# A change to a kernel

A Trainium2 kernel in raw Bass. Each change is traced through the code before it is run; then its result is given, and at the end why.

## The inputs

From the reference program:

~~~python
D_MODEL = 1024
BATCH = 1
SEQ = 512
DEPTH = 1
DEC_BATCH = 8
DEC_SEQ = 1
PAST_LEN = 2048
PAGE_SIZE = 128
ATT_HEADS = 8
ATT_HEAD_DIM = 64
ATT_WIDTH = ATT_HEADS * ATT_HEAD_DIM
MOBA_BLOCK = 256
MOBA_TOPK = 3
ATT_QUERY_CHUNK = 64
M_HEADS = 4
M_WIDTH = D_MODEL
M_V_DIM = M_WIDTH // M_HEADS
M_QK_DIM = M_V_DIM // 2
M_QK_WIDTH = M_HEADS * M_QK_DIM
M_CONV = 4
M_CHUNK = 64
NORM_EPS = 1e-6
NEG_SCORE = -1e30
COLUMN_WIDTHS = (ATT_WIDTH, ATT_WIDTH, ATT_WIDTH, ATT_WIDTH, 2 * M_QK_WIDTH, M_WIDTH, M_WIDTH, M_WIDTH,
                 2 * M_HEADS, D_MODEL, D_MODEL)
kernel_name = "moba_mlstm_gated_parallel_decoder_step"
F32 = jnp.float32
_drawn_inputs = setup_inputs
def setup_inputs(seed: int = 0) -> dict:
    key = jax.random.key(seed)
    ks = jax.random.split(key, 24)
    n_pages = PAST_LEN // PAGE_SIZE
    n_phys = (DEC_BATCH * n_pages * 5) // 4
    d_in = sum(COLUMN_WIDTHS)
    def nrm(k, shape, s=1.0):
        return s * jax.random.normal(k, shape, F32)
    page_table = jax.random.permutation(ks[0], n_phys)[:DEC_BATCH * n_pages]
    page_table = page_table.reshape(DEC_BATCH, n_pages).astype(jnp.int32)
    b_if = jnp.concatenate([nrm(ks[1], (DEPTH, M_HEADS), 0.1),
                            jnp.linspace(3.0, 6.0, M_HEADS, dtype=F32)[None] + nrm(ks[2], (DEPTH, M_HEADS), 0.1)],
                           axis=-1)
    return {
        "x_prompt": nrm(ks[3], (BATCH, SEQ, D_MODEL)),
        "x_sample": nrm(ks[4], (DEC_BATCH, DEC_SEQ, D_MODEL)),
        "cache_k": nrm(ks[5], (DEPTH, n_phys, PAGE_SIZE, ATT_HEADS, ATT_HEAD_DIM)),
        "cache_v": nrm(ks[6], (DEPTH, n_phys, PAGE_SIZE, ATT_HEADS, ATT_HEAD_DIM)),
        "state_C": nrm(ks[7], (DEPTH, DEC_BATCH, M_HEADS, M_V_DIM, M_QK_DIM)),
        "state_n": nrm(ks[8], (DEPTH, DEC_BATCH, M_HEADS, M_QK_DIM)),
        "state_m": nrm(ks[9], (DEPTH, DEC_BATCH, M_HEADS), 0.5),
        "state_conv": nrm(ks[10], (DEPTH, DEC_BATCH, M_CONV - 1, 2 * M_QK_WIDTH)),
        "page_table": page_table,
        "c_prompt": nrm(ks[11], (BATCH, D_MODEL)),
        "c_sample": nrm(ks[12], (DEC_BATCH, D_MODEL)),
        "w_ada": nrm(ks[13], (DEPTH, D_MODEL, 3 * D_MODEL), 0.5 * D_MODEL ** -0.5),
        "b_ada": nrm(ks[14], (DEPTH, 3 * D_MODEL), 0.02),
        "norm_g": 1.0 + nrm(ks[15], (DEPTH, D_MODEL), 0.05),
        "w_in": nrm(ks[16], (DEPTH, D_MODEL, d_in), D_MODEL ** -0.5),
        "b_if": b_if,
        "w_conv": nrm(ks[17], (DEPTH, M_CONV, 2 * M_QK_WIDTH), M_CONV ** -0.5),
        "b_conv": nrm(ks[18], (DEPTH, 2 * M_QK_WIDTH), 0.02),
        "m_norm_g": 1.0 + nrm(ks[19], (DEPTH, M_WIDTH), 0.05),
        "w_att": nrm(ks[20], (DEPTH, ATT_WIDTH, D_MODEL), ATT_WIDTH ** -0.5),
        "w_mlstm": nrm(ks[21], (DEPTH, M_WIDTH, D_MODEL), M_WIDTH ** -0.5),
        "w_out": nrm(ks[22], (DEPTH, D_MODEL, D_MODEL), D_MODEL ** -0.5),
        "final_g": 1.0 + nrm(ks[23], (D_MODEL,), 0.05),
    }
def setup_inputs(seed=0):
    import zlib
    import numpy as np
    out = dict(_drawn_inputs(seed))
    spreads = {}
    factors = {'cache_k': 8.0, 'cache_v': 8.0, 'm_norm_g': 8.0}
    for name, (base, spread) in spreads.items():
        noise = np.random.default_rng([zlib.crc32(name.encode()), seed]).standard_normal(out[name].shape)
        drawn = base * np.exp(spread * noise) if base else spread * noise
        out[name] = __import__('jax').numpy.asarray(drawn.astype(out[name].dtype))
    for name, factor in factors.items():
        out[name] = (out[name] * factor).astype(out[name].dtype)
    return out
~~~

## The kernel

This version passes the check below. Parts that the changes do not touch are left out, as marked.

~~~python
from contextlib import ExitStack
import concourse.bass as bass
from concourse import mybir
ALU = mybir.AluOpType
ACT = mybir.ActivationFunctionType
F32 = mybir.dt.float32
F32R = mybir.dt.float32r
I32 = mybir.dt.int32
AX = mybir.AxisListType.X
P = 128
D = 1024
KT = D // P
T = 512
TT = T // P
B = 8
NT = T + B
HALF = NT // 2
AH, DH = 8, 64
# ... lines 19 to 21 left out
MH, MQ, MV = 4, 128, 256
LOW = 32
SROWS, MROWS = LOW + B, LOW + MH
# ... lines 25 to 29 left out
SCALE = DH ** -0.5
KSCALE = MQ ** -0.5
# ... lines 32 to 34 left out
T_ATT, T_ML = 0, 16
T_GATE = T_ML + 32
T_WA = T_GATE + 16
T_WM = T_WA + 8
# ... lines 39 to 44 left out
class Chain:
    def __init__(self, eng, sem):
        self.eng, self.sem, self.base, self.k = eng, sem, 0, 0
    def __call__(self, ins):
        ins.then_inc(self.sem, 1)
        self.k += 1
        self.eng.wait_ge(self.sem, self.base + self.k)
    def loop(self, i, per):
        self.start = self.base + self.k
        self.base, self.k, self.per = self.start + i * per, 0, per
    def end(self, trips):
        assert self.k == self.per, (self.k, self.per)
        self.base, self.k = self.start + trips * self.per, 0
def decoder_step(nc, I, O):
# ... lines 59 to 71 left out
    with ExitStack() as ctx:
        names = set()
        def sb(name, shape, dt=F32):
            return ctx.enter_context(nc.sbuf_tensor("sb_" + name, shape, dt))
        def sem(name):
            assert name not in names
            names.add(name)
            return ctx.enter_context(nc.semaphore(name))
        ps = ctx.enter_context(nc.psum_tensor("ps", [P, 8, 512], F32))
# ... lines 81 to 84 left out
        ident = sb("ident", [P, P])
        ones = sb("ones", [P, P])
# ... lines 87 to 90 left out
        earlier = sb("earlier", [B, NBLK, NBLK])
# ... lines 92 to 99 left out
        hH = sb("hH", [P, KT, NT], F32R)
        hL = sb("hL", [P, KT, NT], F32R)
# ... lines 102 to 141 left out
        def work(n, shape=None, **kw):
            ap = arenaB[:, used[0]:used[0] + n]
            used[0] += n
            assert used[0] <= 11904, used
            return ap.rearrange(shape, **kw) if shape else ap
# ... lines 147 to 157 left out
        kN = work(TT * P, "p (j n) -> p j n", j=TT)
        prA = work(2 * TT * T, "p (e j n) -> p e j n", e=2, j=TT)
        pT = [[work(T - k * P) for k in range(TT)] for _ in range(2)]
        used[0] = 0
        pre = work(2 * (NT + 4), "p (e n) -> p e n", e=2)
        cacc = work(2 * T, "p (e n) -> p e n", e=2)
        qkc = work(2 * T, "p (e n) -> p e n", e=2)
        mvT = work(2 * NT, "p (u n) -> p u n", u=2)
# ... lines 166 to 175 stand in the diff
        sga = work(KT * NT, "p (k n) -> p k n", k=KT)
        sgm = work(KT * NT, "p (k n) -> p k n", k=KT)
        cS = work(2 * D, "p (s n) -> p s n", s=2)
        cW = (work(D), score)
        used[0] = 0
        oT = work(2 * NT, "p (s n) -> p s n", s=2)
        oS = work(2 * B, "p (s n) -> p s n", s=2)
# ... lines 183 to 193 left out
        ssq = work(5 * KT, "p (c j) -> p c j", c=KT)
# ... lines 195 to 197 left out
        G = sb("G", [P, 5, 2 * MH])
        gf = sb("gf", [P, 5, MH])
        lf = sb("lf", [P, 5, MH])
        bc = sb("bc", [P, TT, MH])
# ... lines 202 to 211 stand in the diff
        MR = sb("MR", [MROWS, T])
        m0 = sb("m0", [B, MH])
        gs = sb("gs", [B, 4, MH])
        aw = sb("aw", [B, 2, MH])
# ... lines 216 to 232 left out
        preN = scr[0:11, 512:1536]
        stT = sb("stT", [P, KT, 3 * B])
        cvS = sb("cvS", [P, KT, B])
        cvP = sb("cvP", [P, KT, B])
# ... lines 237 to 243 stand in the diff
        ksN = kqN[0:B, :].rearrange("p (a n) -> p a n", a=2)
        nN = qsN[0:B, :].rearrange("p (h n) -> p h n", h=MH)
        nT = scr[0:B, 0:512].rearrange("p (h n) -> p h n", h=MH)
        dS = sb("dS", [B, 3, MH])
# ... lines 248 to 253 left out
        ld_c, ld_vec, ld_small, ld_x = (sem(n) for n in ("ld_c", "ld_vec", "ld_small", "ld_x"))
        ld_st, ld_n, ld_xo = (sem(n) for n in ("ld_st", "ld_n", "ld_xo"))
        ld_ada = [sem(f"ld_ada{i}") for i in range(2)]
        ld_w = [sem(f"ld_w{i}") for i in range(4)]
        ld_page = [sem(f"ld_page{i}") for i in range(KV_SLOTS)]
        ld_C = [sem(f"ld_C{i}") for i in range(2)]
        hi_done = sem("hi_done")
        lo_done = sem("lo_done")
        z_half = sem("z_half")
        z_done = sem("z_done")
        z_free = sem("z_free")
        page_free = [sem(f"page_free{i}") for i in range(KV_SLOTS)]
        pair_free = [sem(f"pair_free{i}") for i in range(2)]
        pool_mult = sem("pool_mult")
        consts, ss_set, c_silu, c_T, v_col = (
            sem(n) for n in ("consts", "ss_set", "c_silu", "c_T", "v_col"))
        ada_used, ada_ev, t_mod, mod_rdy, x_sq, x_var, x_std, x_nrm = (
            sem(n) for n in ("ada_used", "ada_ev", "t_mod", "mod_rdy", "x_sq", "x_var", "x_std", "x_nrm"))
        t_x, xT_act, xT_dve = (sem(n) for n in ("t_x", "xT_act", "xT_dve"))
        h_dve, h_hi, h_lo, qp_ev, q_mm, q_ev, wif_zero = (
            sem(n) for n in ("h_dve", "h_hi", "h_lo", "qp_ev", "q_mm", "q_ev", "wif_zero"))
        gt_mm, gt_ev, g_mm, g_dve, g_act, g_pe, st_ev = (
            sem(n) for n in ("gt_mm", "gt_ev", "g_mm", "g_dve", "g_act", "g_pe", "st_ev"))
        selc_rdy, qbc_mm, qbc_rdy, qk_done, smx, sexp, rinv_rdy, pnorm, pt_mm, pt_ev, pt4_ev = (
            sem(n) for n in ("selc_rdy", "qbc_mm", "qbc_rdy", "qk_done", "smx", "sexp", "rinv_rdy", "pnorm", "pt_mm", "pt_ev",
                           "pt4_ev"))
# ... lines 280 to 287 stand in the diff
            sem(n) for n in ("pv_mm", "hn_ev", "rs1_rdy", "rs2_rdy", "norm_rdy", "cc_mm", "c_ev", "ht_mm", "ym_done", "v_one"))
        sam_pe, sam_dve, sam_act, abc_rdy = sem("sam_pe"), sem("sam_dve"), sem("sam_act"), sem("abc_rdy")
        mr_hi, mr_lo = sem("mr_hi"), sem("mr_lo")
        selg_rdy, kq_mm, cw_rdy, c_used, kq_used, cnew_rdy = (
            sem(n) for n in ("selg_rdy", "kq_mm", "cw_rdy", "c_used", "kq_used", "cnew_rdy"))
        fin_pe, fin_dve, fin_act, ya_rdy, ya_hi, ym_hi, ya_lo, ym_lo = (
            sem(n) for n in ("fin_pe", "fin_dve", "fin_act", "ya_rdy", "ya_hi", "ym_hi", "ya_lo", "ym_lo"))
        uu_rdy, u_hi, u_lo, ot_act, ot_rdy, ot_mm, y_acc, y_sq, y_var, y_std, y_rdy, y_gain, y_act, q_lo, kq_lo = (
            sem(n) for n in ("uu_rdy", "u_hi", "u_lo", "ot_act", "ot_rdy", "ot_mm", "y_acc", "y_sq", "y_var", "y_std", "y_rdy", "y_gain", "y_act",
                               "q_lo", "kq_lo"))
        st_k, st_v, st_misc, st_pre, st_c, st_y = (
            sem(n) for n in ("st_k", "st_v", "st_misc", "st_pre", "st_c", "st_y"))
        st_C = [sem(f"st_C{i}") for i in range(2)]
        dve_chain, act_chain, pool_chain = sem("dve_chain"), sem("act_chain"), sem("pool_chain")
# ... lines 302 to 305 left out
        def _(sp):
# ... lines 307 to 339 left out
            sp.dma_start(bif[:, :], I["b_if"][0:1].broadcast_to([P, 2 * MH])).then_inc(ld_small, 16)
# ... lines 341 to 376 left out
            def mlstm(h, following, hh):
                n = T_ML + 8 * h + 4
                for j in range(8):
                    tile(j, n + j, ml_tile(j + 4, h) if j < 4 else following(j - 4, hh))
                    if j < 2:
                        value_pages(j + 6, h - 1, False)
                    else:
                        value_pages(j - 2, h, False)
# ... lines 385 to 398 left out
            def states(e, t):
                sp.wait_ge(c_used, 2 * t + e + 1)
                sp.dma_start(cS[:, e].rearrange("p (u d) -> p u d", u=KT),
                             state_c[:, bass.ds(2 * t + e, 1)].rearrange("v o u d -> v (o u) d")).then_inc(ld_C[e], 16)
# ... lines 403 to 438 left out
        def _(pe):
            mm = nc.tensor.matmul
            tr = nc.tensor.transpose
            def ztile(j, n, xH, xL, ks=KT, part_ready=None, pages_of=None, parts=(0, 1)):
                s = j % 2
                for half in parts:
                    if half == 0:
                        pe.wait_ge(z_free, n + 1)
                    pe.wait_ge(lo_done, 2 * n + 9 + half)
                    for k in range(half * ks // 2, (half + 1) * ks // 2):
                        if part_ready:
                            pe.wait_ge(part_ready, 2 + k + (half if part_ready is h_lo else 1))
                        for w, xs_ in ((wH, (xH, xL)), (wL, (xH,))):
                            for x in xs_:
                                for a in range(2):
                                    last = mm(ps[:, 2 * s + a, 0:HALF], w[:, s, k, :], x[:, k, a * HALF:(a + 1) * HALF],
                                              start=(k == 0 and w is wH and x is xH), stop=(k == ks - 1 and w is wL))
                    if half == 0:
                        last.then_inc(z_half, 1)
                if pages_of is not None:
                    last = page_sums(pages_of, 2 * s + 1, HALF)
                if 1 in parts:
                    last.then_inc(z_done, 1)
# ... lines 462 to 504 left out
            tr(ps[:, 3, P:P + V_ROWS], vrow, ident[0:V_ROWS, 0:V_ROWS]).then_inc(t_x, 1)
# ... lines 506 to 513 left out
            pe.wait_ge(mod_rdy, 2)
# ... lines 515 to 527 left out
            pe.wait_ge(mod_rdy, 4)
# ... lines 529 to 561 left out
            def query_copy(e, t, bank):
                pe.wait_ge(selc_rdy, 2 * t + e + 1)
                mm(ps[:, bank, :], selc[:, e, :], qsr, start=True, stop=True).then_inc(qbc_mm, 1)
            def attention(t, before):
# ... lines 566 to 575 left out
                else:
# ... lines 577 to 579 left out
                    mm(ps[0:SROWS, 6, :], groupsum2, modp[:, 0, :], start=True, stop=True).then_inc(q_mm, 1)
                    pe.wait_ge(consts, 3)
                    pe.wait_ge(gt_ev, 1)
                    for j in range(TT + 1):
                        tok = slice(j * P, min((j + 1) * P, NT))
# ... lines 585 to 594 left out
                else:
                    pe.wait_ge(g_dve, 3)
# ... lines 597 to 599 left out
                    last.then_inc(g_pe, 1)
                pe.wait_ge(z_free, n + 4)
                qk(0, t)
                ztile(2, n + 2, hH, hL, parts=(0, 1) if before else (0,))
                if not before:
                    pe.wait_ge(g_dve, 4)
                    for j in range(TT):
                        last = tr(ps[0:MROWS, 7, j * P:(j + 1) * P], ec2[:, j, :], ident[:, :])
                    last.then_inc(g_pe, 1)
                    ztile(2, n + 2, hH, hL, parts=(1,))
# ... lines 610 to 616 stand in the diff
                for j in range(TT):
                    last = tr(ps[:, 7, j * P:(j + 1) * P], kT[:, j * P:(j + 1) * P], ident[:, :])
                last.then_inc(kn_mm, 1)
                ztile(3, n + 3, hH, hL, parts=(0, 1) if before else (1,))
                pe.wait_ge(kn_ev, t + 1)
                pe.wait_ge(z_free, n + 5)
                for j in range(TT):
                    last = tr(ps[:, 7, j * P:(j + 1) * P], vT[:, j * P:(j + 1) * P], ident[:, :])
# ... lines 625 to 630 left out
            attention(0, False)
            with pe.Fori(0, PAIRS - 1) as t:
                attention(t + 1, True)
            def spread_max(h):
                pe.wait_ge(selm_rdy, h + 1)
# ... lines 636 to 645 stand in the diff
                    ztile(3, n + 3, hH, hL)
# ... lines 647 to 658 stand in the diff
                    pe.wait_ge(sel_dve, 5)
                    mm(ps[:, 7, 128:192], ones[0:B * AH, :], dg64[:, :], start=True, stop=True).then_inc(sel_pe, 1)
                    pe.wait_ge(mx_read, 1)
                    spread_max(0)
                    ztile(2, n + 6, hH, hL)
# ... lines 664 to 708 stand in the diff
                last.then_inc(ht_mm, 1)
            ztile(0, T_ML, hH, hL)
            pe.wait_ge(pnorm, 2 * PAIRS)
            ptrans(1)
            ztile(1, T_ML + 1, hH, hL)
# ... lines 714 to 735 left out
            ztile(5, T_ML + 5, hH, hL)
            pe.wait_ge(ada_ev, 5)
            modulation(6, 6)
            pe.wait_ge(sel_dve, 3)
            mm(ps[:, 7, :], ones[0:B, :], pend.rearrange("p b n -> p (b n)"), start=True, stop=True).then_inc(sel_pe, 1)
            pe.wait_ge(ada_ev, 6)
# ... lines 742 to 749 stand in the diff
            pe.wait_ge(ym_done, 1 + MH)
            pe.wait_ge(sam_dve, 1)
            mm(ps[:, 7, 0:64], ones[0:B, :], dgS[:, :, :].rearrange("p b n -> p (b n)"), start=True, stop=True)\
                .then_inc(sam_pe, 1)
            for k in range(KT):
                last = tr(ps[0:11, 4 + k // 4, (k % 4) * P:(k % 4 + 1) * P], preS[:, k, :], ident[:, :])
# ... lines 756 to 776 left out
            page_sums(MH, 7, P).then_inc(ys_mm, 1)
            pe.wait_ge(sam_act, 3)
            pe.wait_ge(kq_lo, 1)
            def key_query(e, t):
                pe.wait_ge(selg_rdy, 2 * t + e + 1)
                pe.wait_ge(kq_used, 2 * t + e + 1)
                if e == 1:
                    pe.wait_ge(ys_ev, 1)
# ... lines 785 to 795 left out
            mm(ps[:, 7, 64:96], ones[0:B, :], dgS[:, :, 0:MH], start=True, stop=True).then_inc(sam_pe, 1)
# ... lines 797 to 808 left out
            pe.wait_ge(mod_rdy, 5)
# ... lines 810 to 819 left out
            def out_turn(s, j):
# ... lines 821 to 824 left out
                tr(ps[0:B, 5 + 2 * s, 0:P], oT[:, s, T:NT], ident[:, :]).then_inc(ot_mm, 1)
# ... lines 826 to 849 left out
            mm(ps[0:B, 5, :], groupsum[:, 0:B], groups, start=True, stop=True).then_inc(ot_mm, 1)
# ... lines 851 to 853 left out
        def _(act):
            chain = Chain(act, act_chain)
            f = nc.scalar.activation
            def high(j, n, quad, ks=KT, after_short=False):
                act.wait_ge(ld_w[j % 4], 16 * (quad + 1))
                for half, used in ((0, z_done if after_short else z_half), (1, z_done)):
                    part = slice(half * ks // 2, (half + 1) * ks // 2)
                    act.wait_ge(used, n + 1)
                    f(wH[:, j % 2, part], wraw[:, j % 4, part], ACT.Copy).then_inc(hi_done, 1)
            def leave(j, n, dst, func, last=None):
                act.wait_ge(z_done, n + 3)
                ins = f(halves(dst), zps(j % 2), func)
                if last is not None:
                    ins = f(last, ps[:, 2 * (j % 2) + 1, HALF - last.shape[-1]:HALF], func)
                ins.then_inc(z_free, 1)
# ... lines 869 to 871 left out
            def chunk(buf, i):
                return buf[:, bass.ds(i, 1), :].rearrange("p o n -> p (o n)")
# ... lines 874 to 889 left out
            f(cN, cN, ACT.Silu).then_inc(c_silu, 1)
# ... lines 891 to 910 left out
            def prompt_high(half):
# ... lines 912 to 914 left out
                for k in range(4 * half, 4 * half + 4):
                    if k % 2 == 0:
                        act.wait_ge(h_dve, 2 + k // 2 + half)
                    else:
                        act.wait_ge(mod_rdy, 2 * half + 2)
# ... lines 920 to 943 left out
            def gate_logs():
                act.wait_ge(g_dve, 2)
                chain(f(gf[:, :, :], gf[:, :, :], ACT.Exp))
                f(gf[:, :, :], gf[:, :, :], ACT.Ln, bias=1.0).then_inc(g_act, 1)
            def gate_exps():
                act.wait_ge(g_dve, 6)
# ... lines 950 to 955 stand in the diff
            def rows_out(dst, t):
                return dst.rearrange("o b (j p) h d -> p (o b j) (h d)", p=P)[:, :, bass.ds(t * P, P)]
            def weights(e, t):
                act.wait_ge(smx, 2 * t + e + 1)
                for q, b, c in ((3, 4, 0), (2, 5, 0), (0, 5, 384), (1, 6, 0)):
                    last = f(prA[:, e, q, 0:(q + 1) * P], ps[:, b, c:c + (q + 1) * P], ACT.Exp,
                             bias=nmx[:, e, q:q + 1], scale=SCALE, accum_out=rsum[:, e, q:q + 1])
                last.then_inc(sexp, 1)
            def normalise(e, t):
                act.wait_ge(rinv_rdy, 2 * t + e + 1)
                for q in range(TT):
                    last = f(prA[:, e, q, 0:(q + 1) * P], prA[:, e, q, 0:(q + 1) * P], ACT.Copy,
                             scale=rinv[:, e, q:q + 1])
# ... lines 969 to 987 left out
            def attention(t, before):
                n, quad = T_ATT + 4 * t, t
# ... lines 990 to 1057 left out
            f(MRr, MR[:, :], ACT.Copy).then_inc(mr_hi, 1)
            f(selm, rowsel[0:MROWS, 0, :], ACT.Copy).then_inc(selm_rdy, 1)
            for e in range(2):
                act.wait_ge(cv_rdy, e + 1)
                f(qkc[:, e, :], ps[:, 4 + e, :], ACT.Silu).then_inc(sg_rdy, 1)
# ... lines 1063 to 1068 left out
            leave(1, T_ML + 5, go[:, 1, :], ACT.Sigmoid, chunk(goS, 1))
            def choice_weights():
                act.wait_ge(sel_dve, 6)
                f(score, score, ACT.Exp, scale=SCALE)
                f(selfp[:, :, :], selfp[:, :, :], ACT.Exp, scale=SCALE).then_inc(sel_act, 1)
            def sums_leave(h, bank, col):
                return f(yaS[:, :, bass.ds(2 * h - 2, 2)].rearrange("p c e -> p e c"),
# ... lines 1076 to 1087 stand in the diff
            def mlstm(h, first):
                n, quad = T_ML + 8 * h, T_ML // 4 + 2 * h
                if first:
                    decays(h, True)
                else:
                    high(2, n + 2, quad)
# ... lines 1094 to 1101 left out
                    for e in range(2):
                        act.wait_ge(cv_rdy, 2 * h + e + 1)
                        f(qkc[:, e, :], ps[:, 4 + e, :], ACT.Silu).then_inc(sg_rdy, 1)
                    high(0, n + 4, quad + 1)
                    leave(0, n + 2, mvT[:, 0, :], ACT.Copy, chunk(vS, 2 * h))
                    high(1, n + 5, quad + 1)
# ... lines 1108 to 1120 stand in the diff
                for q in range(TT):
                    last = f(sqh[:, q, :], ps[:, 4 + q, 0:MV], ACT.Square, accum_out=ssm[:, q:q + 1])
                last.then_inc(hn_ev, 1)
                act.wait_ge(rs1_rdy, h + 1)
                f(dl[:, 1, :], dl[:, 3, :], ACT.Sqrt).then_inc(rs2_rdy, 1)
# ... lines 1126 to 1140 left out
                act.wait_ge(cc_mm, h + 1)
                act.wait_ge(st_c, 32 * h + 32)
                f(cout[:, 0:2 * P], ps[:, 7, 0:2 * P], ACT.Copy)
                f(cout[0:1, 2 * P:3 * P], ps[0:1, 7, 2 * P:3 * P], ACT.Copy).then_inc(c_ev, 1)
                act.wait_ge(c_ev, h + 2)
                act.dma_start(O["C_p"][0, 0].rearrange("h (u v) d -> v (h u) d", v=P)[:, bass.ds(2 * h, 2), :],
                              cout[:, 0:2 * P].rearrange("p (u d) -> p u d", u=2)).then_inc(st_c, 16)
# ... lines 1148 to 1156 stand in the diff
            act.wait_ge(sam_dve, 2)
            f(cvS2[:, :, 0:B], cvS[:, :, :], ACT.Silu)
            f(cvS2[:, :, LOW:LOW + B], cvS[:, :, :], ACT.Silu).then_inc(sam_act, 1)
            act.wait_ge(ym_done, 1 + MH)
            act.wait_ge(st_c, 32 * MH + 32)
            high(2, T_GATE + 2, T_GATE // 4)
# ... lines 1163 to 1181 left out
            act.wait_ge(ys_mm, 1)
            sums_leave(MH, 7, P).then_inc(ys_ev, 1)
# ... lines 1184 to 1191 left out
            with act.Fori(0, 3) as i:
                n, quad = T_GATE + 4 * i + 4, T_GATE // 4 + i + 1
# ... lines 1194 to 1214 left out
            with act.Fori(0, 2) as t:
                n, quad = T_WM + 4 * t, T_WM // 4 + t
# ... lines 1217 to 1250 left out
            def token_scale(i, var):
                act.wait_ge(y_var, var)
                f(yN[:, i, 0:D // 2], yN[:, i, 0:D // 2], ACT.Copy, scale=ssq[:, 5, i:i + 1]).then_inc(y_act, 1)
# ... lines 1254 to 1289 left out
        def _(pool):
            chain = Chain(pool, pool_chain)
            tt = nc.gpsimd.tensor_tensor
            def fill(ap, value, pattern, mult, op, other, base=0):
# ... lines 1294 to 1307 left out
            fill(ident[:, :], 0.0, [[-1, P]], 1, ALU.not_equal, 1.0).then_inc(consts, 1)
            nc.gpsimd.memset(cT, 0.0)
            chain(nc.gpsimd.memset(groupsum[:, :], 0.0))
            for g in range(4):
                chain(nc.gpsimd.affine_select(out=groupsum[:, :], in_=groupsum[:, :], compare_op=ALU.not_equal, fill=1.0,
                                              base=-32 * g, pattern=[[-1, 9]], channel_multiplier=1))
# ... lines 1314 to 1319 left out
            chain(nc.gpsimd.affine_select(out=rowsel[:, :, :], in_=rowsel[:, :, :], compare_op=ALU.not_equal, fill=1.0,
                                          base=-LOW, pattern=[[-1, B + 2], [0, P]], channel_multiplier=1))
# ... lines 1322 to 1332 left out
            for g in range(4):
                chain(nc.gpsimd.affine_select(out=own_head[:, :], in_=own_head[:, :], compare_op=ALU.not_equal, fill=1.0,
                                              base=-40 * g, pattern=[[-1, AH]], channel_multiplier=1))
# ... lines 1336 to 1358 left out
                    low(3, n + 7)
                    key_step(5, t)
            attention(0, True, False)
            with pool.Fori(0, PAIRS - 2) as t:
# ... lines 1363 to 1370 stand in the diff
                heads = page[:, s % 4, :].rearrange("p (g n) -> p g n", n=DH)
                tt(heads, heads, score[:, bass.ds((8 * h + s) * 32, 32)].unsqueeze(2).broadcast_to([P, 32, DH]),
                   ALU.mult).then_inc(pool_mult, 1)
            pool.wait_ge(ya_done, 1 + PAIRS)
            nc.gpsimd.memset(v1[:, :, MV:MV + 1], 1.0).then_inc(v_one, 1)
# ... lines 1376 to 1378 left out
            pool.wait_ge(w_exp, 1)
# ... lines 1380 to 1391 left out
            def mlstm(h, last):
                n = T_ML + 8 * h
                pool.wait_ge(w_exp, h + 1)
                low(0, n + 4)
                causal_weights(h)
                value_step(6, h - 1)
                for j in range(5, 12):
                    low(j % 4, n + j)
                    if j == 5:
                        value_step(7, h - 1)
                    elif j < 10 or not last:
                        value_step(j - 6, h)
# ... lines 1404 to 1409 left out
            tt(yaL[:, :, :], yaT, yaH[:, :, :].bitcast(F32), ALU.subtract).then_inc(ya_lo, 1)
            pool.wait_ge(abc_rdy, 1)
            def decayed_state(e, t):
# ... lines 1413 to 1415 left out
                tt(cW[e].rearrange("p (h n) -> p h n", h=MH), cS[:, e].rearrange("p (h n) -> p h n", h=MH),
                   abc[:, bass.ds(2 * t + e, 1), 0:MH].rearrange("p o h -> p (o h)").unsqueeze(2)
                   .broadcast_to([P, MH, 2 * MQ]), ALU.mult).then_inc(cw_rdy, 1)
# ... lines 1419 to 1443 left out
            with pool.Fori(0, 2) as t:
                n = T_WM + 4 * t
                for j in range(4):
# ... lines 1447 to 1449 left out
                    tt(uL[:, c, :], sgm[:, c, :], uH[:, c, :].bitcast(F32), ALU.subtract).then_inc(u_lo, 1)
# ... lines 1451 to 1456 left out
        def _(dve):
# ... lines 1458 to 1460 left out
            def over(ap, n):
                return ap.unsqueeze(len(ap.shape)).broadcast_to(list(ap.shape) + [n])
# ... lines 1463 to 1472 left out
            v.tensor_scalar(rstd[:, :], ss[:, :], 1.0 / D, EPS, ALU.mult, ALU.add).then_inc(x_var, 1)
# ... lines 1474 to 1497 left out
            def low_part(k, half):
                dve.wait_ge(h_hi, k + 2 + half)
                tt(hL[:, k, 0:T], xT[:, k, :], hH[:, k, 0:T].bitcast(F32), ALU.subtract).then_inc(h_lo, 1)
            def prompt_half(half, bank):
# ... lines 1502 to 1505 left out
                v.scalar_tensor_tensor(hscale[:, part, :], modT[:, 8 + 4 * half:12 + 4 * half, :], 1.0,
                                       over(vcol[:, V_G + 4 * half:V_G + 4 * half + 4], 9), ALU.add, ALU.mult).then_inc(mod_rdy, 2)
                dve.wait_ge(mod_rdy, 2 * half + 2)
                dve.wait_ge(xT_dve, 3)
                chain(tt(hS[:, part, 0:B], xsT[:, part], hscale[:, part, 0:B], ALU.mult))
                tt(hS[:, part, 0:B], hS[:, part, 0:B], modT[:, part, 0:B], ALU.add).then_inc(h_dve, 1)
                prompt_part(4 * half)
                dve.wait_ge(h_hi, 5 * half + 1)
                tt(hL[:, part, T:NT], hS[:, part, 0:B], hH[:, part, T:NT].bitcast(F32), ALU.subtract).then_inc(h_lo, 1)
# ... lines 1515 to 1521 left out
            def gates_in():
# ... lines 1523 to 1526 left out
                tt(G[0:B, TT, :], ps[0:B, 5, 32:40], bif[0:B, :], ALU.add).then_inc(g_dve, 1)
                dve.wait_ge(g_dve, 1)
                fg_ = G[:, :, MH:2 * MH]
                chain(v.tensor_scalar(gf[:, :, :], fg_, -1.0, None, ALU.mult))
                tt(gf[:, :, :], gf[:, :, :], fg_, ALU.min).then_inc(g_dve, 1)
                dve.wait_ge(q_ev, 1)
                rows = slice(LOW, SROWS)
                tt(qsr[rows], qsN[rows, :], qsr[rows].bitcast(F32), ALU.subtract).then_inc(q_lo, 1)
                dve.wait_ge(g_act, 1)
                v.scalar_tensor_tensor(lf[:, :, :], fg_, 0.0, gf[:, :, :], ALU.min, ALU.subtract).then_inc(g_dve, 1)
                dve.wait_ge(g_dve, 3)
            def gate_sums():
                dve.wait_ge(g_pe, 1)
                chain(v.tensor_copy(bc[:, :, :].rearrange("p j h -> p (j h)"), ps[:, 7, 0:16]))
                for dst in (ec[:, :, :], ec2[:, :, 0:MH], ec2[:, :, LOW:MROWS]):
                    last = tt(dst, G[:, 0:TT, 0:MH], bc[:, :, :], ALU.subtract)
                last.then_inc(g_dve, 1)
# ... lines 1544 to 1554 stand in the diff
                tt(aw[:, 1, :], G[0:B, TT, 0:MH], gs[:, 1, :], ALU.subtract).then_inc(g_dve, 1)
            def states_convolved():
                dve.wait_ge(st_ev, 1)
                st3 = stT[:, :, :].rearrange("p k (b j) -> p k b j", j=3)
                chain(tt(cvP[:, :, :], st3[:, :, :, 0], over(vcol[:, V_WC:V_WC + KT], B), ALU.mult))
                chain(tt(cvP[:, :, :], cvP[:, :, :], over(vcol[:, V_BC:V_BC + KT], B), ALU.add))
# ... lines 1561 to 1659 left out
            tt(MRr[LOW:MROWS], MR[LOW:MROWS, :], MRr[LOW:MROWS].bitcast(F32), ALU.subtract).then_inc(mr_lo, 1)
# ... lines 1661 to 1682 left out
            bias_added(slice(16, 24), 6, 0).then_inc(mod_rdy, 1)
# ... lines 1684 to 1688 left out
            v.tensor_scalar(dg64[:, :], ident[0:B * AH, 0:B * AH], mx64[:, 0:1], None, ALU.mult).then_inc(sel_dve, 1)
            dve.wait_ge(sel_pe, 6)
            chain(tt(mx3, ps[:, 7, 128:192].rearrange("p (b h) -> p b h", b=B), selfp[:, :, :], ALU.max))
            dve.sem_inc(mx_read, 1)
            tt(by_bh, by_bh, over(mx3, PAGES), ALU.subtract)
            tt(selfp[:, :, :], selfp[:, :, :], mx3, ALU.subtract).then_inc(sel_dve, 1)
            def choice_sums():
                dve.wait_ge(sel_act, 2)
                v.tensor_reduce(mx3, by_bh, AX, ALU.add).then_inc(sel_dve, 1)
            def choice_total():
                dve.wait_ge(sel_pe, 7)
                chain(tt(mx3, ps[:, 7, 256:320].rearrange("p (b h) -> p b h", b=B), selfp[:, :, :], ALU.add))
                dve.sem_inc(mx_read, 1)
# ... lines 1702 to 1705 left out
            def value_pair(s, h, first):
                e, half = s // 4, s % 4 // 2
                dve.wait_ge(pool_mult, 3 * PAIRS - 1 + 8 * h + s + 2)
                if half == 0:
                    v.tensor_reduce(vhalf, vpairs[0], AX, ALU.add).then_inc(pair_free[0], 1)
# ... lines 1711 to 1714 left out
                v.tensor_reduce(vacc[e], vpairs[1], AX, ALU.add).then_inc(pair_free[1], 1)
                dve.wait_ge(pair_free[1], 2 * h + e + 1)
                dve.sem_inc(vsum_rdy, 1)
            def norm(h):
# ... lines 1719 to 1728 left out
                v.tensor_scalar(dl[:, 3, :], var, 1.0 / MV, EPS, ALU.mult, ALU.add).then_inc(rs1_rdy, 1)
                dve.wait_ge(rs2_rdy, h + 1)
                chain(v.reciprocal(var, dl[:, 1, :]))
                tt(dl[:, 2, :], var, dl[:, 4, :], ALU.mult).then_inc(norm_rdy, 1)
            def samples_joined():
                dve.wait_ge(g_act, 3)
                awf = aw[:, :, :].rearrange("p a h -> p (a h)")
                tt(dgS[:, :, :], awf.unsqueeze(1).broadcast_to([B, B, 2 * MH]), over(ident[0:B, 0:B], 2 * MH), ALU.mult)\
                    .then_inc(sam_dve, 1)
                v.memset(cvS2, 0.0)
                chain(tt(cvS[:, :, :], cvS[:, :, :], cvP[:, :, :], ALU.add))
                dve.sem_inc(sam_dve, 1)
            def mlstm(h, first):
                n = T_ML + 8 * h
# ... lines 1743 to 1767 stand in the diff
                value_pair(0, h, first)
                if h == MH - 1:
                    samples_joined()
                dve.wait_ge(z_free, n + 10)
                dve.wait_ge(ht_mm, h + 1)
                for u in range(2):
                    last = v.scalar_tensor_tensor(ps[:, 4 + u, :], ps[:, 4 + u, :], vcol[:, bass.ds(2 * h + (V_MG + u), 1)],
                                                  go[:, u, 0:T], ALU.mult, ALU.mult)
                chain(last)
                tt(ymT[:, bass.ds(2 * h, 2), 0:T], ps[:, 4:6, :], gz[:, :, 0:T], ALU.mult).then_inc(ym_done, 1)
                value_pair(2, h, first)
# ... lines 1779 to 1805 left out
            tt(vacc[1].rearrange("p (h n) -> p h n", h=AH), ps[:, 6, :].rearrange("p (h n) -> p h n", h=AH),
               over(own_head[:, :], DH), ALU.mult).then_inc(vsum_rdy, 1)
# ... lines 1808 to 1813 left out
            dve.wait_ge(ys_ev, 1)
# ... lines 1815 to 1824 left out
            def new_state(e, t, leaving=None):
# ... lines 1826 to 1834 left out
                tt(cW[e], cW[e], cS[:, e], ALU.add).then_inc(cnew_rdy, 1)
# ... lines 1836 to 1841 left out
                v.tensor_reduce(Cq[:, :, bass.ds(2 * t + e, 1)].rearrange("p k o -> p (k o)"),
                                cS[:, e].rearrange("p (k n) -> p k n", k=KT), AX, ALU.add).then_inc(c_used, 1)
# ... lines 1844 to 1869 left out
            v.tensor_scalar(rmsS[:, :, :], rmsS[:, :, :], 1.0 / MV, EPS, ALU.mult, ALU.add).then_inc(fin_dve, 1)
# ... lines 1871 to 1875 left out
            tt(hL[:, 4:KT, 0:T], ymT[:, 4:KT, 0:T], hH[:, 4:KT, 0:T].bitcast(F32), ALU.subtract).then_inc(ym_lo, 1)
            attention_leaves(6)
            dve.wait_ge(ym_hi, 2)
            tt(hL[:, :, T:NT], ymT[:, :, T:NT], hH[:, :, T:NT].bitcast(F32), ALU.subtract).then_inc(ym_lo, 1)
# ... lines 1880 to 1893 left out
            def turned(j, count):
# ... lines 1895 to 1897 left out
                tt(xs2[:, col], xs2[:, col], ps[0:B, 5 + 2 * (j % 2), 0:P], ALU.add).then_inc(y_acc, 1)
            def wide_low(j):
                dve.wait_ge(ym_hi, 2 + j - 3)
                col = slice((j - 4) * P, (j - 3) * P)
                tt(hL[:, :, col], wraw[:, j % 4], hH[:, :, col].bitcast(F32), ALU.subtract).then_inc(kq_lo, 1)
# ... lines 1903 to 1975 left out
~~~

## The check

Each version is built for the chip and then run in the instruction-level simulator with its race detector on. The run must end, and the outputs must be finite and agree with the reference within bounds. A version can fail by a data race, a semaphore race, a deadlock, NaN or inf, wrong values, a read of memory that it has not written, or a refusal by the build. The simulator fills memory that was never written with NaN and refuses most reads of bytes that still belong to an earlier tile.

## Change 1, to the kernel above

~~~diff
--- before.py
+++ after.py
@@ -166,10 +166,11 @@
         v1 = work(TT * 257, "p (j n) -> p j n", j=TT)
         go = work(2 * NT, "p (u n) -> p u n", u=2)
         gz = work(2 * NT, "p (u n) -> p u n", u=2)
-        wtF = work(4 * 640)
+        wt = work(TT * P, "p (j n) -> p j n", j=TT)
+        qd = work(T - P)
         sqh = cacc[:, :, :].rearrange("p e n -> p (e n)").rearrange("p (q n) -> p q n", q=TT)
-        wt = wtF.rearrange("p (j n) -> p j n", n=640)
-        hn = wtF[:, 0:TT * 257].rearrange("p (j n) -> p j n", j=TT)
+        hn = sqh
+        Cs = work(TT * (MV + 1), "p (j n) -> p j n", j=TT)
         kw = work(TT * P, "p (j n) -> p j n", j=TT)
         cout = work(3 * P)
         used[0] = 0
@@ -202,10 +203,13 @@
         ec = sb("ec", [P, TT, MH])
         mt = sb("mt", [P, TT, MH])
         em = sb("em", [P, TT, MH])
+        Rb = sb("Rb", [P, TT, MH])
+        wa = sb("wa", [P, 2 * TT - 1, MH])
         scr = sb("scr", [P, 1536])
         eR = scr[0:MROWS, 0:T]
         groupsum2 = scr[:, 1024:1024 + SROWS]
         ec2 = scr[:, 1072:1072 + TT * MROWS].rearrange("p (j n) -> p j n", j=TT)
+        ends = scr[0:MH, 1216:1216 + TT * MH].rearrange("p (j n) -> p j n", j=TT)
         cvS2 = scr[:, 0:KT * SROWS].rearrange("p (k n) -> p k n", k=KT)
         gT = scr[:, 0:NT]
         wif = scr[:, 1280:1536].rearrange("p (k n) -> p k n", k=KT)
@@ -237,7 +241,6 @@
         vS = sb("vS", [P, KT, B])
         goS = sb("goS", [P, KT, B])
         gzS = sb("gzS", [P, KT, B])
-        wsc = sb("wsc", [P, TT])
         dl = sb("dl", [P, 5, TT])
         ssm = sb("ssm", [P, TT])
         kqN = sb("kqN", [SROWS, 2 * AW])
@@ -280,8 +283,8 @@
         kn_mm, kn_ev, vn_mm, vn_ev, pv_done, ya_done = (
             sem(n) for n in ("kn_mm", "kn_ev", "vn_mm", "vn_ev", "pv_done", "ya_done"))
         sel_pe, sel_dve, sel_act, mx_read = sem("sel_pe"), sem("sel_dve"), sem("sel_act"), sem("mx_read")
-        vsum_rdy, ys_mm, ys_ev, selm_rdy, mb_mm, w_exp, w_rdy, wsc_rdy = (
-            sem(n) for n in ("vsum_rdy", "ys_mm", "ys_ev", "selm_rdy", "mb_mm", "w_exp", "w_rdy", "wsc_rdy"))
+        vsum_rdy, ys_mm, ys_ev, selm_rdy, mb_mm, w_exp, w_rdy, k_mm, cs_rdy = (
+            sem(n) for n in ("vsum_rdy", "ys_mm", "ys_ev", "selm_rdy", "mb_mm", "w_exp", "w_rdy", "k_mm", "cs_rdy"))
         cv_rdy, sg_rdy, st_mm, vt_mm, vt_ev, mpt_rdy, kt_mm, kw_rdy = (
             sem(n) for n in ("cv_rdy", "sg_rdy", "st_mm", "vt_mm", "vt_ev", "mpt_rdy", "kt_mm", "kw_rdy"))
         pv_mm, hn_ev, rs1_rdy, rs2_rdy, norm_rdy, cc_mm, c_ev, ht_mm, ym_done, v_one = (
@@ -610,7 +613,7 @@
                     pe.wait_ge(g_dve, 5)
                     for j in range(TT):
                         last = tr(ps[:, 7, MH * j:MH * j + MH], MR[0:MH, j * P:(j + 1) * P], ident[0:MH, 0:MH])
-                    last.then_inc(g_pe, 1)
+                    mm(ps[:, 7, TT * MH:2 * TT * MH], ones[0:MH, :], ends, start=True, stop=True).then_inc(g_pe, 1)
                     ztile(3, n + 3, hH, hL, parts=(0,))
                     pe.wait_ge(g_dve, 6)
                 pe.wait_ge(ya_done, t + 1)
@@ -636,10 +639,11 @@
                 pe.wait_ge(c_ev, h + 1)
                 pe.wait_ge(mr_lo, 1)
                 mm(ps[:, 7, :], selm, MRr, start=True, stop=True).then_inc(mb_mm, 1)
-            def mlstm(h, first):
+            def mlstm(h, first, begun=False):
                 n = T_ML + 8 * h
                 if not first:
-                    ztile(0, n, hH, hL)
+                    if not begun:
+                        ztile(0, n, hH, hL)
                     ztile(1, n + 1, hH, hL)
                     spread_max(h)
                     ztile(2, n + 2, hH, hL)
@@ -647,12 +651,15 @@
                     pe.wait_ge(hn_ev, 2 * h + 1)
                 pe.wait_ge(sg_rdy, 2 * h + 2)
                 pe.wait_ge(ym_done, h + 1)
-                for k, b, c in ((0, 4, 0), (1, 5, 0), (3, 5, 384), (2, 6, 0)):
-                    if first and b == 6:
-                        pe.wait_ge(mod_rdy, 5)
-                    last = mm(ps[:, b, c:c + T - k * P], qkc[:, 1, k * P:(k + 1) * P], qkc[:, 0, k * P:T],
-                              start=True, stop=True)
+                for k in range(TT):
+                    tok = slice(k * P, (k + 1) * P)
+                    last = mm(ps[:, 4, tok], qkc[:, 1, tok], qkc[:, 0, tok], start=True, stop=True)
                 last.then_inc(st_mm, 1)
+                if first:
+                    pe.wait_ge(mod_rdy, 5)
+                for j in range(TT):
+                    last = tr(ps[:, 6, j * P:(j + 1) * P], qkc[:, 1, j * P:(j + 1) * P], ident[:, :])
+                last.then_inc(kt_mm, 1)
                 if first:
                     pe.wait_ge(sel_dve, 4)
                     tr(ps[0:B * AH, 7, 0:P], mxA[:, :], ident[:, :]).then_inc(sel_pe, 1)
@@ -664,45 +671,41 @@
                 pe.wait_ge(w_exp, h + 1)
                 pe.wait_ge(z_free, n + 6)
                 for u in range(2):
-                    if u == 1:
-                        pe.wait_ge(vt_ev, 2 * h + 1)
                     for j in range(TT):
-                        last = tr(ps[:, 7, j * P:(j + 1) * P], mvT[:, u, j * P:(j + 1) * P], ident[:, :])
+                        last = tr(ps[:, 7 - 2 * u, j * P:(j + 1) * P], mvT[:, u, j * P:(j + 1) * P], ident[:, :])
                     last.then_inc(vt_mm, 1)
-                    if not first:
-                        ztile(u, n + 4 + u, hH, hL)
                 if first:
-                    pe.wait_ge(vt_ev, 2)
+                    pe.wait_ge(vt_ev, 1)
                     pe.wait_ge(sel_dve, 7)
                     mm(ps[:, 7, 256:320], ones[:, :], mxA[:, :], start=True, stop=True).then_inc(sel_pe, 1)
-                pe.wait_ge(mpt_rdy, h + 1)
-                for j in range(TT):
-                    last = tr(ps[:, 6, j * P:(j + 1) * P], qkc[:, 1, j * P:(j + 1) * P], ident[:, :])
-                last.then_inc(kt_mm, 1)
+                else:
+                    ztile(0, n + 4, hH, hL)
                 pe.wait_ge(vt_ev, 2 * h + 2)
                 pe.wait_ge(v_one, 1)
-                if first:
-                    pe.wait_ge(mx_read, 2)
-                for q in (0, 1, 3, 2):
-                    if q == 2:
-                        pe.wait_ge(kw_rdy, h + 1)
-                    for k in range(q + 1):
-                        last = mm(ps[:, 4 + q, 0:MV + 1], wt[:, k, (q - k) * P:(q - k + 1) * P], v1[:, k, :],
-                                  start=(k == 0), stop=(k == q))
+                pe.wait_ge(mpt_rdy, h + 1)
+                pe.wait_ge(kw_rdy, h + 1)
+                for k in range(TT):
+                    if first and k == 3:
+                        pe.wait_ge(mx_read, 2)
+                    last = mm(ps[:, 4 + k, 0:MV + 1], kw[:, k, :], v1[:, k, :], start=True, stop=True)
+                last.then_inc(k_mm, 1)
+                if not first:
+                    ztile(1, n + 5, hH, hL)
+                pe.wait_ge(cs_rdy, h + 1)
+                for q in range(TT):
+                    last = mm(ps[:, 4 + q, 0:MV + 1], wt[:, q, :], v1[:, q, :], start=True, stop=(q == 0))
+                    if q > 0:
+                        last = mm(ps[:, 4 + q, 0:MV + 1], qd[:, (q - 1) * P:q * P], Cs[:, q - 1, :], start=False, stop=True)
                 last.then_inc(pv_mm, 1)
                 if not first:
                     ztile(2, n + 6, hH, hL)
                 ztile(3, n + 7, hH, hL, pages_of=None if first else h)
+                if first:
+                    ztile(0, n + 8, hH, hL)
                 pe.wait_ge(hn_ev, 2 * h + 3)
-                for u in range(3):
-                    for j in range(TT):
-                        if u < 2:
-                            last = mm(ps[:, 7, u * P:(u + 1) * P], v1[:, j, u * P:(u + 1) * P], kw[:, j, :],
-                                      start=(j == 0), stop=(j == TT - 1))
-                        else:
-                            last = mm(ps[0:1, 7, 2 * P:3 * P], ones[:, 0:1], kw[:, j, :],
-                                      start=(j == 0), stop=(j == TT - 1))
-                last.then_inc(cc_mm, 1)
+                for u in range(2):
+                    tr(ps[:, 7, u * P:(u + 1) * P], Cs[:, TT - 1, u * P:(u + 1) * P], ident[:, :])
+                tr(ps[0:1, 7, 2 * P:3 * P], Cs[:, TT - 1, MV:MV + 1], ident[:, :]).then_inc(cc_mm, 1)
                 for u in range(2):
                     for j in range(TT):
                         last = tr(ps[:, 4 + u, j * P:(j + 1) * P], hn[:, j, u * P:(u + 1) * P], ident[:, :])
@@ -742,8 +745,9 @@
             mod_turn(5, 1, 6, 0)
             mod_turn(6, 0, 6, 36)
             mlstm(0, True)
-            with pe.Fori(0, MH - 1) as h:
-                mlstm(h + 1, False)
+            mlstm(1, False, True)
+            with pe.Fori(0, MH - 2) as h:
+                mlstm(h + 2, False)
             ztile(0, T_GATE, hH, hL)
             ztile(1, T_GATE + 1, hH, hL)
             pe.wait_ge(c_ev, 1 + MH)
@@ -950,6 +954,7 @@
                 f(em[:, :, :], mt[:, :, :], ACT.Exp, scale=-1.0).then_inc(g_act, 1)
                 act.wait_ge(g_dve, 7)
                 f(aw[:, :, :], aw[:, :, :], ACT.Exp)
+                f(wa[:, :, :], wa[:, :, :], ACT.Exp)
                 f(gs[:, 2, :], gs[:, 1, :], ACT.Exp, scale=-1.0).then_inc(g_act, 1)
                 act.dma_start(O["m_s"][0], gs[:, 1, :]).then_inc(st_misc, 16)
                 act.dma_start(O["m_p"][0], mt[P - 1:P, TT - 1, :]).then_inc(st_misc, 16)
@@ -1076,12 +1081,12 @@
                          ps[:, bank, col:col + 2 * PAIRS].rearrange("p (e c) -> p e c", e=2), ACT.Copy)
             def decays(h, first):
                 act.wait_ge(mb_mm, h + 1)
-                chain(f(dl[:, 0, 0:1], ps[:, 7, T - 1:T], ACT.Copy, scale=-1.0))
-                f(wsc[:, :], ec[:, :, bass.ds(h, 1)].rearrange("p j o -> p (j o)"), ACT.Exp, bias=dl[:, 0, 0:1])\
-                    .then_inc(wsc_rdy, 1)
                 f(selm, chunk(rowsel[0:MROWS], h + 1), ACT.Copy).then_inc(selm_rdy, 1)
                 for k in range(TT):
-                    last = f(wt[:, k, 0:T - k * P], ps[:, 7, k * P:T], ACT.Exp, bias=ec[:, k, bass.ds(h, 1)], scale=-1.0)
+                    f(wt[:, k, :], ps[:, 7, k * P:(k + 1) * P], ACT.Exp, bias=ec[:, k, bass.ds(h, 1)], scale=-1.0)
+                for k in range(1, TT):
+                    last = f(qd[:, (k - 1) * P:k * P], ps[:, 7, k * P:(k + 1) * P], ACT.Exp, bias=Rb[:, k - 1, bass.ds(h, 1)],
+                             scale=-1.0)
                 last.then_inc(w_exp, 1)
                 if first:
                     choice_weights()
@@ -1108,13 +1113,13 @@
                     leave(1, n + 3, mvT[:, 1, :], ACT.Copy, chunk(vS, 2 * h + 1))
                 for u in range(2):
                     act.wait_ge(vt_mm, 2 * h + u + 1)
-                    f(v1[:, :, u * P:(u + 1) * P], ps[:, 7, :].rearrange("p (j n) -> p j n", j=TT), ACT.Copy)\
+                    f(v1[:, :, u * P:(u + 1) * P], ps[:, 7 - 2 * u, :].rearrange("p (j n) -> p j n", j=TT), ACT.Copy)\
                         .then_inc(vt_ev, 1)
-                    if first:
-                        if u == 1:
-                            high(0, n + 8, quad + 2)
-                            leave(0, n + 6, gz[:, 0, :], ACT.Silu, chunk(gzS, 2 * h))
-                    else:
+                if first:
+                    high(0, n + 8, quad + 2)
+                    leave(0, n + 6, gz[:, 0, :], ACT.Silu, chunk(gzS, 2 * h))
+                else:
+                    for u in range(2):
                         high(2 + u, n + 6 + u, quad + 1)
                         leave(u, n + 4 + u, go[:, u, :], ACT.Sigmoid, chunk(goS, 2 * h + u))
                 act.wait_ge(pv_mm, h + 1)
@@ -1148,9 +1153,7 @@
                 act.dma_start(O["n_p"][0, 0][bass.ds(h, 1), :], cout[0:1, 2 * P:3 * P]).then_inc(st_c, 16)
             mlstm(0, True)
             with act.Fori(0, MH - 1) as h:
-                chain.loop(h, 1)
                 mlstm(h + 1, False)
-            chain.end(MH - 1)
             act.dma_start(O["conv_s"][0, :, 0:2, :], I["state_conv"][0, :, 1:3, :]).then_inc(st_misc, 16)
             def gate_leave(j, t):
                 leave(j, T_GATE + 4 * t + j, chunk((sga, sgm)[j % 2], 2 * t + j // 2), ACT.Sigmoid)
@@ -1363,8 +1366,7 @@
                 attention(t + 1, False, False)
             attention(PAIRS - 1, False, True)
             def causal_weights(h):
-                diag = wt[:, :, 0:P]
-                nc.gpsimd.affine_select(out=diag, in_=diag, compare_op=ALU.is_ge, fill=0.0, base=0,
+                nc.gpsimd.affine_select(out=wt[:, :, :], in_=wt[:, :, :], compare_op=ALU.is_ge, fill=0.0, base=0,
                                         pattern=[[0, TT], [1, P]], channel_multiplier=-1).then_inc(w_rdy, 1)
             def value_step(s, h):
                 pool.wait_ge(ld_page[s % 4], 64 * (8 + 2 * h + s // 4 + 1))
@@ -1544,11 +1546,16 @@
             def gate_max():
                 dve.wait_ge(g_pe, 2)
                 chain(v.tensor_copy(eR, ps[0:MROWS, 7, :]))
-                v.tensor_tensor_scan(MR[:, :], eR, eR, 0.0, ALU.max, ALU.max).then_inc(g_dve, 1)
+                chain(v.tensor_tensor_scan(MR[:, :], eR, eR, 0.0, ALU.max, ALU.max))
+                tt(ends, MR[0:MH, :].rearrange("p (j n) -> p j n", j=TT)[:, :, P - 1:P].broadcast_to([MH, TT, MH]),
+                   ident[0:MH, 0:MH].unsqueeze(1).broadcast_to([MH, TT, MH]), ALU.mult).then_inc(g_dve, 1)
             def gate_stabilisers():
                 dve.wait_ge(g_pe, 3)
                 tt(mt[:, :, :].rearrange("p j h -> p (j h)"), ps[:, 7, 0:16], bc[:, :, :].rearrange("p j h -> p (j h)"),
                    ALU.add).then_inc(g_dve, 1)
+                chain(v.tensor_copy(Rb[:, :, :].rearrange("p j h -> p (j h)"), ps[:, 7, TT * MH:2 * TT * MH]))
+                tt(wa[:, 0:TT, :], ec[:, :, :], Rb[:, :, :], ALU.subtract)
+                tt(wa[:, TT:2 * TT - 1, :], Rb[:, 0:TT - 1, :], Rb[:, 1:TT, :], ALU.subtract)
                 chain(tt(gs[:, 0, :], lf[0:B, TT, :], m0[:, :], ALU.add))
                 chain(tt(gs[:, 1, :], gs[:, 0, :], G[0:B, TT, 0:MH], ALU.max))
                 tt(aw[:, 0, :], gs[:, 0, :], gs[:, 1, :], ALU.subtract)
@@ -1743,25 +1750,30 @@
                 if not first:
                     convolve(0, h)
                     convolve(1, h)
-                if first:
-                    choice_sums()
-                else:
+                if not first:
                     value_pair(4, h - 1, h == 1)
                 dve.wait_ge(st_mm, h + 1)
                 dve.wait_ge(w_rdy, h + 1)
-                for k, b, c in ((0, 4, 0), (1, 5, 0), (3, 5, 384), (2, 6, 0)):
-                    last = v.scalar_tensor_tensor(wt[:, k, 0:T - k * P], wt[:, k, 0:T - k * P], KSCALE,
-                                                  ps[:, b, c:c + T - k * P], ALU.mult, ALU.mult)
-                last.then_inc(mpt_rdy, 1)
+                v.scalar_tensor_tensor(wt[:, :, :], wt[:, :, :], KSCALE, ps[:, 4, :].rearrange("p (j n) -> p j n", j=TT),
+                                       ALU.mult, ALU.mult)
+                tt(qd, qd, qkc[:, 0, P:T], ALU.mult).then_inc(mpt_rdy, 1)
+                dve.wait_ge(kt_mm, h + 1)
+                dve.wait_ge(g_act, 3)
+                v.scalar_tensor_tensor(kw, ps[:, 6, :].rearrange("p (j n) -> p j n", j=TT), KSCALE,
+                                       wa[:, 0:TT, h:h + 1].broadcast_to([P, TT, P]), ALU.mult, ALU.mult).then_inc(kw_rdy, 1)
                 if first:
+                    choice_sums()
                     choice_total()
                 else:
                     value_pair(6, h - 1, h == 1)
-                dve.wait_ge(kt_mm, h + 1)
-                dve.wait_ge(wsc_rdy, h + 1)
-                v.scalar_tensor_tensor(kw, ps[:, 6, :].rearrange("p (j n) -> p j n", j=TT), KSCALE, over(wsc[:, :], P),
-                                       ALU.mult, ALU.mult)\
-                    .then_inc(kw_rdy, 1)
+                dve.wait_ge(k_mm, h + 1)
+                chain(v.tensor_copy(Cs[:, 0, :], ps[:, 4, 0:MV + 1]))
+                for k in range(1, TT):
+                    last = v.scalar_tensor_tensor(Cs[:, k, :], Cs[:, k - 1, :], wa[:, TT + k - 1, h:h + 1],
+                                                  ps[:, 4 + k, 0:MV + 1], ALU.mult, ALU.add)
+                    if k < TT - 1:
+                        chain(last)
+                last.then_inc(cs_rdy, 1)
                 if first:
                     choice_normalise()
                 norm(h)
~~~

### Trace

1. Hunks in order.
 - Arena: `wtF` (2560 words) becomes `wt` (4x128), `qd` (384) and `Cs` (4x257); `hn` becomes `sqh`, which lies in `cacc`.
 - New `Rb` [P,4,4] and `wa` [P,7,4]; `ends` = scr[0:4, 1216:1232].
 - `wsc` and `wsc_rdy` go; `k_mm` and `cs_rdy` come.
 - PE gates: after the MR transposes, a matmul of `ends` into ps[:,7,16:32]; `g_pe` moves onto it.
 - PE mLSTM: scores in bank 4 only, key transposes in 6, value transposes in 7 and 5, chunk states in 4..7, then outputs in 4..7; the final state is transposed from `Cs`. Head 1 is peeled with `begun`.
 - ACT: exp of `wa`; `decays` fills `wt` and `qd`; the value leaves change order; `chain.loop` goes.
 - Pool: mask over all of `wt`.
 - DVE: `ends`, `Rb`, `wa`, then the recurrence for `Cs`.

2. Arena. New size 512+384+1028 = 1924 words against 2560, so the arena shrinks; `Rb` and `wa` add 44 words per partition. `ends` starts at 1216, where `ec2` stops (1072+4*36 = 1216), and stops at 1232, before `wif` at 1280. Space closes.

3. `hn` on `cacc`: does the next head overwrite it before PE transposes it? DVE's `mlstm(h)` executes `dve.wait_ge(ht_mm, h + 1)` before it can reach `convolve(0, h)` of the next head, and PE puts `ht_mm` on the last transpose of `hn`. The next write there is ACT's Square into `sqh`; it is closed by ACT's wait for `pv_mm` of the next head, which PE issues after the transposes of `hn`. The ACT write of `hn` is left out; PE's `hn_ev, 2*h+3` still stands before the reads.

4. `ends`: the scan is now under `chain`, so `MR` has landed before `tt(ends, ...)`. `g_dve` still gets one increment in `gate_max`, on the later instruction, so value 5 covers both `MR` and `ends`. The product leaves MR[h, end of j] on the diagonal, and ones.T @ ends gives it to every partition at column 16+4j+h. The operand is 3-D [4,4,4] with 16 free elements, matching 16 output columns. PE's start flag clears bits, not data, so the transposes in columns 0:16 stay.

5. Bank 7 after `g_pe` 3. The DVE order in `gate_stabilisers` is: wait `g_pe` 3; `tt(mt, ps[:, 7, 0:16], ...)` with `.then_inc(g_dve, 1)`, which is value 6 (`ends` gave 5, `aw` gives 7); then `chain(v.tensor_copy(Rb, ps[:, 7, TT * MH:2 * TT * MH]))`. The read of columns 16:32 comes after the increment to 6.
 PE: `ztile(3, n + 3, hH, hL, parts=(0,))`, `pe.wait_ge(g_dve, 6)`, `pe.wait_ge(ya_done, t + 1)`, then `tr(ps[:, 7, j * P:(j + 1) * P], kT...)` for j = 0..3. The j = 0 transpose writes ps[:,7,0:128], over columns 16:32.
 Question: what makes PE wait until the `Rb` copy has read? `g_dve` 6 fires when `mt` completes, and the copy carries only a `dve_chain` increment, for which PE does not wait here. `g_dve` 7 would cover it, but PE's wait is 6.

6. Could another wait cover it? `ya_done` at t = 0 asks for 1. Pool later waits for `1 + PAIRS`, so one increment precedes the pairs; its place is left out. In the old code the single bank 7 read, `mt`, was guarded by an explicit `g_dve` 6 wait immediately before, which would be needless if that first `ya_done` came after the gates on DVE. `z_free, n + 4` was waited earlier, before `qk(0, t)`, and cannot follow a DVE read that needs `g_pe` 3 issued later. The z tile's waits concern `lo_done` and `z_free`. None of the printed waits orders the copy before the transposes.
 The Trainium skill's PSUM page says TensorE writing and VectorE reading one bank and quadrant at once is a collision, even at disjoint columns, and is not arbitrated. Here the bytes overlap as well. PE may still be in the z tile when value 6 arrives, but the copy is unordered whatever the timing.

7. Remaining: `wa`. `Rb` is chained before its readers. `wa` and `aw` precede `g_dve` 7 on DVE's queue; ACT waits for 7 and puts `g_act` 3 after exp of `wa`, and DVE's `kw` waits for `g_act` 3. Index TT+k-1 for k=1 is 4 = Rb0-Rb1, for k=3 is 6 = Rb2-Rb3, the last of 7. Closed.

8. mLSTM banks. Scores go to bank 4 after `ym_done` h+1 and `sg_rdy` 2h+2. Value transposes u=1 go to bank 5, whose Silu read is covered by `sg_rdy`; u=0 goes to 7 after `w_exp`, which follows ACT's reads there. Chunk states overwrite 4 after `mpt_rdy`, 5 and 7 after `vt_ev` 2h+2, 6 after `kw_rdy`; for the first head, 7 also waits for `mx_read` 2. Outputs wait for `cs_rdy`, the last read of all four. Each bank holds one group, start then accumulate. Closed.

9. Values. `qd` uses Rb[k-1]-M, the reference in which Cs[k-1] is held; `Cs` decays by exp(Rb[k-1]-Rb[k]); the last is relative to M at the end, as `C_p` needs. KSCALE enters once in `wt` and once in `kw`. The 257th column of `v1` carries the normaliser. Closed. Each DVE instruction has at most one PSUM tensor input.

10. Waits and loops. First head: DVE sets `mpt_rdy`, `kw_rdy`, then `choice_sums` (`sel_dve` 7), then `choice_total`. PE wants `sel_dve` 7 after `kt_mm`, which is all that DVE needs from it, so no cycle. `ztile(0, n + 8)` in head 0 follows ACT's `high(0, n+8)` and `leave(0, n+6)`, both before `pv_mm`; `begun` then skips it in head 1, and the loop covers heads 2 and 3. The removed ACT chain was the only one per trip, since `end` asserted one. `Cs` is rewritten only after the next `k_mm`, behind its transposes in PE order.

11. Weighing. The only fault found is step 5: the `Rb` read of bank 7 falls after the increment that releases bank 7 to PE's key transposes. It occurs at t = 0 of attention, before any mLSTM code. The one reservation is the unseen first increment of `ya_done`. The forecast is a data race between DVE's copy into `Rb` and PE's transposes of `kT` in PSUM bank 7.

Verdict before the run: it fails with a data race (chance of passing: 14 in 100).

### Result

The version failed with a data race.

~~~text
PsumBankConflict: PSUM bank conflict (core 0): PE WRITE(ps) and the earlier DVE READ(ps) both use PSUM bank 7, partitions 0-31, and nothing orders them: the earlier instruction is DVE instruction #66 and engine PE is only synchronized with DVE instructions through #65.
Prior Instruction I-9066 : DVE TensorCopy out=[dt.float32@sb_Rb_set:[[16, 128], [1, 16]]] in=[dt.float32@ps_set+3600:[[4096, 128], [1, 16]]]  update:S[dve_chain]++1
Current Instruction I-3543 :  PE Matmult wait:S[ya_done]>=1 out=[dt.float32@ps_set+3584:[[4096, 128], [1, 128]]] in=[dt.float32@sb_ident_set:[[128, 128], [1, 128]], dt.float32@sb_arenaB_set+520:[[11904, 128], [1, 128]]] start_tensor_calc=True stop_tensor_calc=True is_transpose=True tile_size=(128, 128) tile_position=(0, 0) 
~~~

## Trying a fix

Step 5 found it: DVE instruction #66 is the `Rb` copy, PE's writer the j = 0 `kT` transpose, synchronized only through #65. The displayed `ya_done` wait supplies no ordering either. The copy must finish before `g_dve` reaches 6; issuing it ahead of `mt` does that without changing counts.

~~~diff
--- before.py
+++ after.py
@@ -1552,7 +1552,7 @@
             def gate_stabilisers():
                 dve.wait_ge(g_pe, 3)
+                chain(v.tensor_copy(Rb[:, :, :].rearrange("p j h -> p (j h)"), ps[:, 7, TT * MH:2 * TT * MH]))
                 tt(mt[:, :, :].rearrange("p j h -> p (j h)"), ps[:, 7, 0:16], bc[:, :, :].rearrange("p j h -> p (j h)"),
                    ALU.add).then_inc(g_dve, 1)
-                chain(v.tensor_copy(Rb[:, :, :].rearrange("p j h -> p (j h)"), ps[:, 7, TT * MH:2 * TT * MH]))
                 tt(wa[:, 0:TT, :], ec[:, :, :], Rb[:, :, :], ALU.subtract)
                 tt(wa[:, TT:2 * TT - 1, :], Rb[:, 0:TT - 1, :], Rb[:, 1:TT, :], ALU.subtract)
~~~

The chain wait completes the `Rb` copy before `mt` issues, so value 6 of `g_dve` now stands for both reads of bank 7, and `Rb` is still complete before the `wa` subtractions. No semaphore total, chain count or space changes. The remaining risk is a fault that this early race hid in the rewritten mLSTM, such as a bank handover or a left-out use of `hn`; the printed waits make a pass more likely than not. Chance of passing: 77 in 100.

The patched version passed the check.

The run confirms that `g_dve` 6 now implies the finished `Rb` copy, and that no fault the race had hidden fails this check; the patched version was not run on a chip. The patch cures the fault. It gives up releasing `mt` ahead of the copy: ACT's `em` exponentials and PE's transposes now wait for both. PE could instead have waited for `g_dve` 7, which also takes in the `wa` and `aw` subtractions.

## Why change 1 failed

The deciding rule comes from the code and the message: a wait on a semaphore value covers only instructions up to the one that raised it. Before the change, the `mt` add was the printed read of bank 7 in `gate_stabilisers`, and it carried the releasing increment itself.

A chip is exposed too: the Trainium skill's PSUM page says that colliding reads mostly return wrong data and that the collision raises an error. On a chip this kernel was not run.

The trace in hindsight. Steps 5 and 6 decided it, and they hold. Step 6 inferred what `ya_done` 1 means, because its increment is left out; the message settles that doubt.

Step 10 is false where it says `kt_mm` "is all that DVE needs from it": before that DVE also waits for `st_mm` h+1 and for `w_rdy` h+1, which rests through `w_exp` on PE's `mb_mm`, and `choice_total` waits for `sel_pe` 7. PE issues `st_mm` and `mb_mm` before its wait for `sel_dve` 7, and `sel_pe` 7 follows that wait, so the finding of no cycle stands, and the patched version keeps that order. No second fault was named, and the run showed none.

To carry over. When a new access to a PSUM bank or a buffer is added beside one whose semaphore value releases it to another engine, check that the new access completes no later than an increment that the other engine waits for before it reuses the bank or buffer.
